# A change to a kernel

A Trainium2 kernel in Tile for eight cores. Each change is traced through the code before it is run; then its result is given, and at the end why.

## The inputs

From the reference program:

~~~python
D_MODEL = 2048
BATCH = 1
SEQ = 256
DEPTH = 1
D_MIX = D_MODEL
D_CONV = D_MIX // 2
CONV_GROUPS = 16
CONV_WIDTH = 3
D_MLSTM = D_MIX - D_CONV
MLSTM_HEADS = 4
MLSTM_HEAD_DIM = D_MLSTM // MLSTM_HEADS
MLSTM_CHUNK = 64
N_KEYS = 128
N_EXPERTS = N_KEYS * N_KEYS
PEER_HEADS = 8
PEER_TOPK = 16
D_KEY = 256
PEER_BLOCK = 128
EPS = 1e-6
D_IN_PROJ = 3 * D_CONV + 4 * D_MLSTM + 2 * MLSTM_HEADS
kernel_name = "hymba_conv_mlstm_peer_layer"
_drawn_inputs = setup_float32
def setup_float32(seed: int = 0) -> dict:
    key = jax.random.key(0)
    ks = jax.random.split(key, 16)
    f32 = jnp.float32
    nrm = lambda k, shape, s: jax.random.normal(k, shape, f32) * s
    x = jax.random.normal(ks[0], (BATCH, SEQ, D_MODEL), f32)
    norm_mix_g = 1.0 + nrm(ks[1], (DEPTH, D_MODEL), 0.02)
    w_in = nrm(ks[2], (DEPTH, D_MODEL, D_IN_PROJ), D_MODEL ** -0.5)
    b_igate = nrm(ks[3], (DEPTH, MLSTM_HEADS), 0.1)
    b_fgate = jnp.linspace(3.0, 6.0, MLSTM_HEADS, dtype=f32)[None, :] + nrm(ks[4], (DEPTH, MLSTM_HEADS), 0.1)
    conv_w = nrm(ks[5], (DEPTH, CONV_WIDTH, D_CONV), CONV_WIDTH ** -0.5)
    mlstm_norm_g = 1.0 + nrm(ks[6], (DEPTH, D_MLSTM), 0.02)
    w_out = nrm(ks[7], (DEPTH, D_MIX, D_MODEL), D_MIX ** -0.5)
    norm_ffn_g = 1.0 + nrm(ks[8], (DEPTH, D_MODEL), 0.02)
    w_query = nrm(ks[9], (DEPTH, D_MODEL, PEER_HEADS * D_KEY), D_MODEL ** -0.5)
    sub_keys_1 = nrm(ks[10], (DEPTH, N_KEYS, D_KEY // 2), (D_KEY // 2) ** -0.5)
    sub_keys_2 = nrm(ks[11], (DEPTH, N_KEYS, D_KEY // 2), (D_KEY // 2) ** -0.5)
    expert_u = nrm(ks[12], (DEPTH, N_EXPERTS, D_MODEL), D_MODEL ** -0.5)
    expert_v = nrm(ks[13], (DEPTH, N_EXPERTS, D_MODEL), PEER_HEADS ** -0.5)
    norm_final_g = 1.0 + nrm(ks[14], (D_MODEL,), 0.02)
    return {"x": x, "norm_mix_g": norm_mix_g, "w_in": w_in, "b_igate": b_igate,
            "b_fgate": b_fgate, "conv_w": conv_w, "mlstm_norm_g": mlstm_norm_g,
            "w_out": w_out, "norm_ffn_g": norm_ffn_g, "w_query": w_query,
            "sub_keys_1": sub_keys_1, "sub_keys_2": sub_keys_2, "expert_u": expert_u,
            "expert_v": expert_v, "norm_final_g": norm_final_g}
def setup_float32(seed=0):
    import zlib
    import numpy as np
    out = dict(_drawn_inputs(seed))
    spreads = {}
    factors = {'b_igate': 200.0, 'mlstm_norm_g': 11.384, 'norm_final_g': 21.516, 'norm_ffn_g': 11.915}
    for name, (base, spread) in spreads.items():
        noise = np.random.default_rng([zlib.crc32(name.encode()), seed]).standard_normal(out[name].shape)
        drawn = base * np.exp(spread * noise) if base else spread * noise
        out[name] = __import__('jax').numpy.asarray(drawn.astype(out[name].dtype))
    for name, factor in factors.items():
        out[name] = (out[name] * factor).astype(out[name].dtype)
    return out
def setup_inputs():
    return {k: jnp.asarray(v).astype(jnp.bfloat16) for k, v in setup_float32(0).items()}
~~~

## The kernel

This version passes the check below.

~~~python
from concourse import mybir, bass
from concourse.kernels.custom_comms.mesh import tile_mesh_allgather_device, tile_mesh_alltoall_device
from contextlib import ExitStack
RG = [list(range(8))]
ALL = ("core_a", "core_b", "hbm")
F32 = mybir.dt.float32
BF = mybir.dt.bfloat16
H = mybir.dt.float16
U32 = mybir.dt.uint32
ACT = mybir.ActivationFunctionType
ALU = mybir.AluOpType
AX = mybir.AxisListType
EPS = 1e-6
KB = 1024
def input_shard_spec():
    return {
        "norm_ffn_g": (None, ALL),
        "mlstm_norm_g": (None, ALL),
        "conv_w": (None, None, ALL),
        "b_igate": (None, ("core_a", "core_b")),
        "b_fgate": (None, ("core_a", "core_b")),
        "w_out": (None, None, ALL),
        "w_query": (None, None, ALL),
        "expert_u": (None, ALL, None),
        "expert_v": (None, ALL, None),
    }
def kernel(tc, ins, outs):
    nc = tc.nc
    V, A, G, T, S = nc.vector, nc.scalar, nc.gpsimd, nc.tensor, nc.sync
    def after(inst, first, sync):
        cls = mybir.DependencyClass.Sync if sync else mybir.DependencyClass.NoSync
        tc.add_manual_dep(inst.ins, first.ins.name, mybir.DependencyInfo(cls, mybir.DependencyReason.DATA), reason="order")
    with ExitStack() as st:
        pool = lambda n, **k: st.enter_context(tc.sbuf_pool(name=n, bufs=1, **k))
        UTp, RV, RU, R2, R3, RWO, RWQ, C = [pool(n) for n in ("UT", "RV", "RU", "R2", "R3", "RWO", "RWQ", "C")]
        ps = st.enter_context(tc.psum_pool(name="ps", bufs=8))
        def bank(name, tag="m", bufs=6):
            return ps.tile([128, 512], F32, name=name, tag=tag, bufs=bufs)
        pid = S.partition_id()
        x_in = ins["x"][0]
        x = [RV.tile([128, 2048], BF, name=f"x{t}", offset=(30 + 4 * t) * KB) for t in range(2)]
        for t in range(2):
            S.dma_start(out=x[t][:], in_=x_in[t * 128:(t + 1) * 128, :])
        rows = C.tile([32, 128], BF, name="rows")
        A.dma_start(out=rows[0:16, :], in_=ins["norm_mix_g"][0].rearrange("(k p) -> k p", p=128))
        A.dma_start(out=rows[16:18, :], in_=ins["norm_ffn_g"][0].rearrange("(k p) -> k p", p=128))
        A.dma_start(out=rows[18:19, :], in_=ins["mlstm_norm_g"][:, :])
        A.dma_start(out=rows[19:22, :], in_=ins["conv_w"][0])
        bias = C.tile([2, 1], BF, name="bias")
        A.dma_start(out=bias[0:1, :], in_=ins["b_igate"][:, :])
        A.dma_start(out=bias[1:2, :], in_=ins["b_fgate"][:, :])
        w_in = ins["w_in"][0].rearrange("(k p) c -> p k c", p=128)
        wg8 = RV.tile([128, 16, 8], BF, name="wg8", offset=28 * KB)
        S.dma_start(out=wg8[:], in_=w_in[:, :, 7168:7176])
        def wgrp(name, off, at, gate=None):
            t = RV.tile([128, 16, 128], BF, name=name, offset=at * KB)
            i = S.dma_start(out=t[:], in_=w_in[:, :, bass.ds(pid * 128 + off, 128)])
            if gate:
                gate(i)
            return t
        wq = wgrp("wq", 3072, 0)
        wk = wgrp("wk", 4096, 4)
        wv = wgrp("wv", 5120, 8)
        wcx = wgrp("wcx", 0, 16)
        wcc = wgrp("wcc", 2048, 20)
        sk = C.tile([128, 2, 128], BF, name="sk")
        A.dma_start(out=sk[:, 0], in_=ins["sub_keys_1"][0])
        A.dma_start(out=sk[:, 1], in_=ins["sub_keys_2"][0])
        idf = C.tile([128, 128], F32, name="idf")
        idb = C.tile([128, 128], BF, name="idb")
        onef = C.tile([128, 128], F32, name="onef")
        oneh = C.tile([128, 128], H, name="oneh")
        oneb = C.tile([128, 128], BF, name="oneb")
        V.memset(onef[:], 1.0)
        V.memset(oneh[:], 1.0)
        mhalf = C.tile([128, 2], F32, name="mhalf")
        V.memset(mhalf[:], -0.5)
        V.memset(oneb[:], 1.0)
        warm = C.tile([128, 1], F32, name="warm")
        A.preload_act_table_set("natural_log_exp_and_others")
        G.affine_select(out=idf[:], in_=onef[:], pattern=[[-1, 128]], compare_op=ALU.is_equal, fill=0.0,
                        base=0, channel_multiplier=1)
        V.tensor_copy(idb[:], idf[:])
        iota = C.tile([128, 128], H, name="iota")
        G.iota(iota[:], pattern=[[1, 128]], base=0, channel_multiplier=0, allow_small_or_imprecise_dtypes=True)
        cap = C.tile([128, 256], F32, name="cap")
        G.memset(cap[:], 0.0)
        G.affine_select(out=cap[:], in_=cap[:], pattern=[[1, 256]], compare_op=ALU.is_ge, fill=-1e30,
                        base=0, channel_multiplier=-1)
        sel = C.tile([128, 16], BF, name="sel")
        selt = C.tile([128, 16], F32, name="selt")
        V.tensor_reduce(out=selt[:], in_=idf[:].rearrange("p (r a) -> p a r", a=16), op=ALU.add, axis=AX.X)
        V.tensor_copy(sel[:], selt[:])
        i16 = C.tile([128, 16, 16], F32, name="i16")
        G.iota(i16[:], pattern=[[0, 16], [1, 16]], base=0, channel_multiplier=0, allow_small_or_imprecise_dtypes=True)
        wb = bank("wb", "t", 2)
        for i in range(24):
            T.matmul(wb[:, 0:128], lhsT=oneb[:], rhs=oneb[:], start=True, stop=True)
        colp = bank("colp", "t", 2)
        col = C.tile([128, 32], F32, name="col")
        colpb = colp[:].bitcast(BF)
        T.transpose(colpb[:, 0:22], rows[0:22, :], idb[0:22, 0:22])
        V.tensor_copy(col[:, 0:22], colpb[:, 0:22])
        gmix, gffn, gml, cw = col[:, 0:16], col[:, 16:18], col[:, 18:19], col[:, 19:22]
        junk = RV.tile([128, 2048], BF, name="junk", offset=46 * KB)
        ss = C.tile([128, 2], F32, name="ss")
        A.activation(junk[:], x[0][:], ACT.Square, accum_out=ss[:, 0:1])
        junk2 = R3.tile([128, 2048], BF, name="junk2", offset=0)
        V.scalar_tensor_tensor(out=junk2[:], in0=x[1][:], scalar=1.0, in1=x[1][:], op0=ALU.mult, op1=ALU.mult,
                               accum_out=ss[:, 1:2])
        rs = C.tile([128, 2], F32, name="rs")
        def rsqrt(out, in_, scale, tmp):
            V.tensor_scalar(out=tmp, in0=in_, scalar1=scale, scalar2=EPS, op0=ALU.mult, op1=ALU.add)
            G.tensor_tensor(out=out, in0=tmp, in1=mhalf[0:tmp.shape[0], 0:tmp.shape[1]], op=ALU.pow)
        tmp2 = C.tile([128, 2], F32, name="tmp2")
        rsqrt(rs[:], ss[:], 1.0 / 2048, tmp2[:])
        dg = C.tile([128, 2, 128], H, name="dg")
        for t in range(2):
            V.tensor_scalar(out=dg[:, t], in0=idf[:], scalar1=rs[:, t:t + 1], scalar2=None, op0=ALU.mult)
        xnT = RV.tile([128, 16, 256], H, name="xnT", offset=38 * KB)
        for k in range(0, 16, 2):
            b = bank(f"xp{k}")
            for j in range(2):
                for t in range(2):
                    o = j * 256 + t * 128
                    T.matmul(b[:, o:o + 128], lhsT=x[t][:, (k + j) * 128:(k + j + 1) * 128], rhs=dg[:, t], start=True, stop=True)
            b3 = b[:].rearrange("p (j f) -> p j f", j=2)
            if (k // 2) % 2 == 0:
                V.tensor_tensor(out=xnT[:, k:k + 2, :], in0=b3, in1=gmix[:, k:k + 2].unsqueeze(2).broadcast_to([128, 2, 256]), op=ALU.mult)
            else:
                for j in range(2):
                    A.activation(xnT[:, k + j, :], b3[:, j], ACT.Copy, scale=gmix[:, k + j:k + j + 1])
        def bcast_tok(colv, nm):
            d2 = C.tile([128, 2, 128], F32, name="d2" + nm, tag="d2")
            for t in range(2):
                V.tensor_scalar(out=d2[:, t], in0=idf[:], scalar1=colv[:, t:t + 1], scalar2=None, op0=ALU.mult)
            b = bank("bc" + nm)
            T.matmul(b[:, 0:256], lhsT=onef[:], rhs=d2[:].rearrange("p a b -> p (a b)"), start=True, stop=True)
            return b[:, 0:256]
        noff = [0]
        def scr(name, shape=(128, 256), dt=F32):
            n = 1
            for q in shape[1:]:
                n *= q
            by = (n * mybir.dt.size(dt) + 31) // 32 * 32
            t = R2.tile(list(shape), dt, name=name, offset=noff[0])
            noff[0] += by
            assert noff[0] <= 24832, noff[0]
            return t
        selr = scr("selr", (2, 2, 128))
        V.tensor_copy(selr[:], idf[0:2, 0:2].unsqueeze(2).broadcast_to([2, 2, 128]))
        pv = V.partition_id()
        wg = C.tile([128, 16, 2], BF, name="wg")
        for i in range(2):
            V.tensor_copy(wg[:, :, i:i + 1], wg8[:, :, bass.ds((pv // 2) + 4 * i, 1)])
        gp = bank("gp")
        for k in range(16):
            T.matmul(gp[0:2, 0:256], lhsT=wg[:, k], rhs=xnT[:, k], start=k == 0, stop=k == 15)
        biasf = C.tile([2, 1], F32, name="biasf")
        V.tensor_copy(biasf[:], bias[:])
        gsb = scr("gsb", (2, 256))
        V.tensor_scalar(out=gsb[:], in0=gp[0:2, 0:256], scalar1=biasf[:, 0:1], scalar2=None, op0=ALU.add)
        gb = bank("gb")
        for i in range(2):
            T.matmul(gb[:, i * 256:(i + 1) * 256], lhsT=selr[:, i], rhs=gsb[:], start=True, stop=True)
        ib, fb = gb[:, 0:256], gb[:, 256:512]
        def proj(w, b, o):
            for k in range(16):
                T.matmul(b[:, o:o + 256], lhsT=w[:, k], rhs=xnT[:, k], start=k == 0, stop=k == 15)
        qk = RV.tile([128, 2, 256], H, name="qk", offset=29 * KB)
        qkp = bank("qkp")
        proj(wq, qkp, 0)
        proj(wk, qkp, 256)
        A.activation(qk[:, 0], qkp[:, 0:256], ACT.Copy)
        V.tensor_scalar(out=qk[:, 1], in0=qkp[:, 256:512], scalar1=1.0 / 16, scalar2=None, op0=ALU.mult)
        QK = RV.tile([128, 8, 512], H, name="QK", offset=50 * KB)
        tile_mesh_allgather_device(tc, QK[:], qk[:].rearrange("p a b -> p (a b)"), "R p f -> S p R f", replica_groups=RG, stream="a")
        vp = bank("vp")
        for l in range(2):
            for k in range(16):
                T.matmul(vp[:, l * 128:(l + 1) * 128], lhsT=xnT[:, k, l * 128:(l + 1) * 128], rhs=wv[:, k], start=k == 0, stop=k == 15)
        vs = scr("vs", (128, 2, 128), H)
        vsi = A.activation(vs[:], vp[:, 0:256].rearrange("p (l f) -> p l f", l=2), ACT.Copy)
        def gated(inst):
            after(inst, vsi, True)
        wcb = wgrp("wcb", 1024, 24, gated)
        wo = wgrp("wo", 6144, 12, gated)
        xown = C.tile([128, 2, 256], BF, name="xown")
        S.dma_start(out=xown[:], in_=x_in.rearrange("(t p) c -> p t c", p=128)[:, :, bass.ds(pid * 256, 256)])
        wout = RWO.tile([128, 16, 256], BF, name="wout", offset=0)
        S.dma_start(out=wout[:], in_=ins["w_out"][0].rearrange("(k p) c -> p k c", p=128))
        VG = RV.tile([128, 8, 256], H, name="VG", offset=58 * KB)
        tile_mesh_allgather_device(tc, VG[:], vs[:].rearrange("p a b -> p (a b)"), "R p f -> S p R f", replica_groups=RG, stream="b")
        lf = scr("lf")
        t1 = scr("t1")
        A.activation(t1[:], fb, ACT.Abs)
        A.activation(t1[:], t1[:], ACT.Exp, scale=-1.0)
        A.activation(t1[:], t1[:], ACT.Ln, bias=1.0)
        V.scalar_tensor_tensor(out=lf[:], in0=fb, scalar=0.0, in1=t1[:], op0=ALU.min, op1=ALU.subtract)
        Bc = scr("Bc")
        V.tensor_tensor_scan(out=Bc[:], data0=onef[:, 0:1].broadcast_to([128, 256]), data1=lf[:], initial=0.0, op0=ALU.mult, op1=ALU.add)
        av = scr("av")
        V.tensor_tensor(out=av[:], in0=ib, in1=Bc[:], op=ALU.subtract)
        Mx = scr("Mx")
        V.tensor_tensor_scan(out=Mx[:], data0=av[:], data1=av[:], initial=0.0, op0=ALU.max, op1=ALU.max)
        acol = C.tile([128, 2], F32, name="acol")
        t2 = scr("t2", (128, 128))
        for l in range(2):
            V.scalar_tensor_tensor(out=t2[:], in0=av[:, l * 128:(l + 1) * 128], scalar=1.0, in1=idf[:], op0=ALU.mult,
                                   op1=ALU.mult, accum_out=acol[:, l:l + 1])
        D = scr("D", (128, 384))
        V.scalar_tensor_tensor(out=D[:, 0:256], in0=Mx[:], scalar=acol[:, 0:1], in1=cap[:], op0=ALU.subtract, op1=ALU.min, reverse0=True)
        V.scalar_tensor_tensor(out=D[:, 256:384], in0=Mx[:, 128:256], scalar=acol[:, 1:2], in1=cap[:, 0:128], op0=ALU.subtract, op1=ALU.min, reverse0=True)
        A.activation(D[:], D[:], ACT.Exp)
        em = scr("em")
        V.tensor_tensor(out=em[:], in0=Bc[:], in1=Mx[:], op=ALU.add)
        A.activation(em[:], em[:], ACT.Exp, scale=-1.0)
        op_ = bank("op")
        proj(wo, op_, 0)
        sg = scr("sg")
        V.tensor_scalar(out=sg[:], in0=op_[:, 0:256], scalar1=-1.0, scalar2=40.0, op0=ALU.mult, op1=ALU.min)
        A.activation(sg[:], sg[:], ACT.Exp)
        A.activation(sg[:], sg[:], ACT.Ln, bias=1.0)
        qks = scr("qks", (128, 2, 512), H)
        V.tensor_copy(qks[:], QK[:, bass.ds((pv // 2) * 2, 2), :])
        vo = scr("vo", (128, 1, 256), H)
        V.tensor_copy(vo[:], VG[:, bass.ds((pv // 2) * 2 + (pv + 1) % 2, 1), :])
        sp = bank("sp")
        for l in range(2):
            o = 256 if l else 0
            n = 128 if l else 256
            for h in range(2):
                T.matmul(sp[:, o:o + n], lhsT=qks[:, h, 256 + l * 128:256 + (l + 1) * 128], rhs=qks[:, h, l * 128:256], start=h == 0, stop=h == 1)
        SD = scr("SD", (128, 384), H)
        V.tensor_tensor(out=SD[:], in0=sp[:, 0:384], in1=D[:], op=ALU.mult)
        hp = bank("hp")
        for v in range(2):
            w0, w1 = (vs[:, 0], vs[:, 1]) if v == 0 else (vo[:, 0, 0:128], vo[:, 0, 128:256])
            T.matmul(hp[:, v * 256:(v + 1) * 256], lhsT=w0, rhs=SD[:, 0:256], start=True, stop=False)
            T.matmul(hp[:, v * 256 + 128:(v + 1) * 256], lhsT=w1, rhs=SD[:, 256:384], start=False, stop=True)
        np_ = bank("np")
        T.matmul(np_[:, 0:256], lhsT=oneh[:], rhs=SD[:, 0:256], start=True, stop=False)
        T.matmul(np_[:, 128:256], lhsT=oneh[:], rhs=SD[:, 256:384], start=False, stop=True)
        den = scr("den")
        V.scalar_tensor_tensor(out=den[:], in0=np_[:, 0:256], scalar=-1.0, in1=em[:], op0=ALU.mult, op1=ALU.max)
        V.tensor_tensor(out=den[:], in0=np_[:, 0:256], in1=den[:], op=ALU.max)
        V.tensor_scalar(out=den[:], in0=den[:], scalar1=1e12, scalar2=1e-3, op0=ALU.min, op1=ALU.mult)
        V.tensor_tensor(out=den[:], in0=den[:], in1=den[:], op=ALU.mult)
        sq = scr("sq", (128, 2, 256), BF)
        A.activation(sq[:], hp[:].rearrange("p (v f) -> p v f", v=2), ACT.Square)
        mp = bank("mp")
        for v in range(2):
            T.matmul(mp[:, 0:256], lhsT=oneb[:], rhs=sq[:, v], start=v == 0, stop=v == 1)
        fs = scr("fs")
        V.scalar_tensor_tensor(out=fs[:], in0=mp[:, 0:256], scalar=1.0 / 256, in1=den[:], op0=ALU.mult, op1=ALU.add)
        A.activation(fs[:], fs[:], ACT.Ln)
        V.scalar_tensor_tensor(out=fs[:], in0=fs[:], scalar=-0.5, in1=sg[:], op0=ALU.mult, op1=ALU.subtract)
        A.activation(fs[:], fs[:], ACT.Exp)
        mT = C.tile([128, 256], H, name="mT")
        V.scalar_tensor_tensor(out=mT[:], in0=hp[:, 0:256], scalar=gml, in1=fs[:], op0=ALU.mult, op1=ALU.mult)
        cxp, ccp = bank("cxp"), bank("cxp")
        proj(wcx, cxp, 0)
        proj(wcc, cxp, 256)
        proj(wcb, ccp, 0)
        cx = scr("cx")
        A.copy(cx[:], cxp[:, 0:256])
        cu = scr("cu", (128, 258))
        V.memset(cu[:, 0:2], 0.0)
        V.tensor_tensor(out=cu[:, 2:258], in0=cxp[:, 256:512], in1=cx[:], op=ALU.mult)
        cy = scr("cy")
        V.tensor_scalar(out=cy[:], in0=cu[:, 0:256], scalar1=cw[:, 0:1], scalar2=None, op0=ALU.mult)
        V.scalar_tensor_tensor(out=cy[:], in0=cu[:, 1:257], scalar=cw[:, 1:2], in1=cy[:], op0=ALU.mult, op1=ALU.add)
        V.scalar_tensor_tensor(out=cy[:], in0=cu[:, 2:258], scalar=cw[:, 2:3], in1=cy[:], op0=ALU.mult, op1=ALU.add)
        cT = C.tile([128, 256], H, name="cT")
        V.tensor_tensor(out=cT[:], in0=ccp[:, 0:256], in1=cy[:], op=ALU.mult)
        sm = C.tile([128, 2], F32, name="sm")
        V.tensor_scalar(out=sm[:], in0=rs[:], scalar1=1.0, scalar2=None, op0=ALU.min)
        ssq = C.tile([128, 2], F32, name="ssq")
        V.scalar_tensor_tensor(out=ssq[:], in0=sm[:], scalar=EPS, in1=sm[:], op0=ALU.mult, op1=ALU.mult)
        sbc = C.tile([128, 256], F32, name="sbc")
        A.copy(sbc[:], bcast_tok(sm, "s"))
        skT = C.tile([128, 2, 128], BF, name="skT")
        skp = bank("skp", "t", 2)
        skpb = skp[:].bitcast(BF)
        for i in range(2):
            T.transpose(skpb[:, i * 128:(i + 1) * 128], sk[:, i], idb[:])
        V.tensor_copy(skT[:], skpb[:, 0:256].rearrange("p (a b) -> p a b", a=2))
        A1 = R3.tile([128, 16, 256], H, name="A1", offset=0)
        tile_mesh_allgather_device(tc, A1[:, 0:8], cT[:], "R p f -> S p R f", replica_groups=RG, stream="a")
        tile_mesh_allgather_device(tc, A1[:, 8:16], mT[:], "R p f -> S p R f", replica_groups=RG, stream="b")
        xm = [bank(f"xm{c}") for c in range(2)]
        for c in range(2):
            for t in range(2):
                T.matmul(xm[c][:, t * 128:(t + 1) * 128], lhsT=xown[:, t, c * 128:(c + 1) * 128], rhs=idb[:], start=t == 0, stop=False)
            for k in range(8):
                T.matmul(xm[c][:, 0:256], lhsT=wout[:, k, c * 128:(c + 1) * 128], rhs=A1[:, k], start=False, stop=False)
        x2 = R2.tile([128, 2, 256], F32, name="x2", offset=16640)
        x2s = R2.tile([128, 2, 256], F32, name="x2s", offset=16640 + 2048)
        x2q = R2.tile([128, 2, 256], BF, name="x2q", offset=16640 + 4096)
        A2 = [R2.tile([128, 8, 260], H, name=f"A2{c}", offset=c * 4160) for c in range(2)]
        e1 = None
        for c in range(2):
            for k in range(8, 16):
                mm = T.matmul(xm[c][:, 0:256], lhsT=wout[:, k, c * 128:(c + 1) * 128], rhs=A1[:, k], start=False, stop=k == 15)
                e1 = e1 or mm
            pay = C.tile([128, 260], H, name=f"pay{c}")
            V.tensor_tensor(out=x2s[:, c], in0=xm[c][:, 0:256], in1=sbc[:], op=ALU.mult)
            A.copy(x2[:, c], xm[c][:, 0:256])
            A.activation(x2q[:, c], x2s[:, c], ACT.Square)
            V.tensor_scalar(out=pay[:, 0:256], in0=x2s[:, c], scalar1=gffn[:, c:c + 1], scalar2=None, op0=ALU.mult)
            s2p = bank("s2p")
            for t in range(2):
                T.matmul(s2p[:, t:t + 1], lhsT=x2q[:, c, t * 128:(t + 1) * 128], rhs=oneb[:, 0:1], start=True, stop=True)
            V.tensor_copy(pay[:, 256:260].bitcast(F32), s2p[:, 0:2])
            tile_mesh_allgather_device(tc, A2[c][:].bitcast(U32), pay[:].bitcast(U32), "R p f -> S p R f", replica_groups=RG, stream="ab"[c])
        wqry = RWQ.tile([128, 16, 256], BF, name="wqry", offset=0)
        after(S.dma_start(out=wqry[:], in_=ins["w_query"][0].rearrange("(k p) c -> p k c", p=128)), e1, True)
        qp = [bank(f"qp{h}") for h in range(2)]
        q0 = None
        for c in range(2):
            for h in range(2):
                for r in range(8):
                    mm = T.matmul(qp[h][:, 0:256], lhsT=wqry[:, 2 * r + c, h * 128:(h + 1) * 128], rhs=A2[c][:, r, 0:256],
                                  start=c == 0 and r == 0, stop=c == 1 and r == 7)
            q0 = mm
        ssr = C.tile([128, 2, 2], F32, name="ssr")
        for c in range(2):
            V.tensor_reduce(out=ssr[:, c], in_=A2[c][:, :, 256:260].bitcast(F32).rearrange("p r t -> p t r"), op=ALU.add, axis=AX.X)
        ss2 = C.tile([128, 2], F32, name="ss2")
        V.tensor_tensor(out=ss2[:], in0=ssr[:, 0], in1=ssr[:, 1], op=ALU.add)
        e2 = V.scalar_tensor_tensor(out=ss2[:], in0=ss2[:], scalar=1.0 / 2048, in1=ssq[:], op0=ALU.mult, op1=ALU.add)
        r2 = C.tile([128, 2], F32, name="r2")
        G.tensor_tensor(out=r2[:], in0=ss2[:], in1=mhalf[:], op=ALU.pow)
        rbc = R2.tile([128, 256], F32, name="rbc", offset=16640 + 5120)
        rbh = C.tile([128, 256], H, name="rbh")
        rb = bcast_tok(r2, "r")
        V.tensor_copy(rbh[:], rb)
        A.copy(rbc[:], rb)
        q2T = R3.tile([128, 2, 256], H, name="q2T", offset=6 * KB)
        for h in range(2):
            V.tensor_tensor(out=q2T[:, h], in0=qp[h][:, 0:256], in1=rbc[:], op=ALU.mult)
        xn2 = R2.tile([128, 16, 256], H, name="xn2", offset=8448)
        for c in range(2):
            for r in range(0, 8, 2):
                V.tensor_tensor(out=xn2[:, c * 8 + r:c * 8 + r + 2], in0=A2[c][:, r:r + 2, 0:256],
                                in1=rbh[:].unsqueeze(1).broadcast_to([128, 2, 256]), op=ALU.mult)
        scp = bank("scp")
        sc3 = scp[:].rearrange("p (g n) -> p g n", g=4)
        for t in range(2):
            for h in range(2):
                T.matmul(sc3[:, 2 * t + h], lhsT=q2T[:, h, t * 128:(t + 1) * 128], rhs=skT[:, h], start=True, stop=True)
        xt = bank("xt")
        for t in range(2):
            for c in range(2):
                T.transpose(xt[:, t * 256 + c * 128:t * 256 + (c + 1) * 128], x2[:, c, t * 128:(t + 1) * 128], idf[:])
        x2t = RV.tile([128, 2, 256], BF, name="x2t", offset=62 * KB)
        A.copy(x2t[:], xt[:].rearrange("p (t f) -> p t f", t=2))
        x2tok = [RWO.tile([16, 8, 256], BF, name=f"x2tok{t}", offset=4 * KB * t) for t in range(2)]
        for t in range(2):
            tile_mesh_alltoall_device(tc, x2tok[t][:], x2t[:, t], "R (S a) c -> S a R c", replica_groups=RG, stream="c")
        rep = R3.tile([128, 4, 128], F32, name="rep", offset=0)
        v16 = C.tile([128, 4, 16], F32, name="v16")
        x16 = C.tile([128, 4, 16], U32, name="x16")
        for g in range(4):
            V.max(v16[:, g, 0:8], sc3[:, g])
            V.max_index(x16[:, g, 0:8], v16[:, g, 0:8], sc3[:, g])
            V.match_replace(rep[:, g], v16[:, g, 0:8], sc3[:, g], -3.0e38)
            V.max(v16[:, g, 8:16], rep[:, g])
            V.max_index(x16[:, g, 8:16], v16[:, g, 8:16], rep[:, g])
        xf = C.tile([128, 4, 16], F32, name="xf")
        V.tensor_copy(xf[:], x16[:])
        cand = R3.tile([128, 2, 16, 16], F32, name="cand", offset=2 * KB)
        cand2 = R3.tile([128, 2, 256], F32, name="cand2", offset=4 * KB)
        sc = C.tile([128, 2, 16], F32, name="sc")
        ci = C.tile([128, 2, 16], U32, name="ci")
        for t in range(2):
            V.tensor_tensor(out=cand[:, t], in0=v16[:, 2 * t].unsqueeze(2).broadcast_to([128, 16, 16]),
                            in1=v16[:, 2 * t + 1].unsqueeze(1).broadcast_to([128, 16, 16]), op=ALU.add)
            cf = cand[:, t].rearrange("p a b -> p (a b)")
            V.max(sc[:, t, 0:8], cf)
            V.max_index(ci[:, t, 0:8], sc[:, t, 0:8], cf)
            V.match_replace(cand2[:, t], sc[:, t, 0:8], cf, -3.0e38)
            V.max(sc[:, t, 8:16], cand2[:, t])
            V.max_index(ci[:, t, 8:16], sc[:, t, 8:16], cand2[:, t])
        D3 = C.tile([128, 2, 3, 16], F32, name="D3")
        se = C.tile([128, 2, 16], F32, name="se")
        V.tensor_tensor(out=se[:], in0=sc[:], in1=sc[:, :, 0:1].broadcast_to([128, 2, 16]), op=ALU.subtract)
        ge = C.tile([128, 2, 16], F32, name="ge")
        A.activation(ge[:], se[:], ACT.Exp)
        ab = C.tile([128, 2, 2, 16], U32, name="ab")
        abf = C.tile([128, 2, 2, 16], F32, name="abf")
        V.tensor_scalar(out=ab[:, :, 0], in0=ci[:], scalar1=4, scalar2=None, op0=ALU.logical_shift_right)
        V.tensor_scalar(out=ab[:, :, 1], in0=ci[:], scalar1=15, scalar2=None, op0=ALU.bitwise_and)
        V.tensor_copy(abf[:], ab[:])
        eq = [R3.tile([128, 16, 16], F32, name=f"eq{i}", offset=(6 + i) * KB) for i in range(2)]
        for t in range(2):
            for i in range(2):
                e = eq[i]
                V.tensor_tensor(out=e[:], in0=i16[:], in1=abf[:, t, i].unsqueeze(2).broadcast_to([128, 16, 16]), op=ALU.is_equal)
                V.tensor_tensor(out=e[:], in0=e[:], in1=xf[:, 2 * t + i].unsqueeze(1).broadcast_to([128, 16, 16]), op=ALU.mult)
                V.tensor_reduce(out=D3[:, t, i], in_=e[:], op=ALU.add, axis=AX.X)
        gz = C.tile([128, 2], F32, name="gz")
        V.tensor_reduce(out=gz[:], in_=ge[:], op=ALU.add, axis=AX.X)
        V.reciprocal(gz[:], gz[:])
        V.tensor_tensor(out=D3[:, :, 2], in0=ge[:], in1=gz[:].unsqueeze(2).broadcast_to([128, 2, 16]), op=ALU.mult)
        ut = [UTp.tile([128, 16, 128], BF, name=f"ut{e}") for e in range(16)]
        un, und = [], []
        for e in range(16):
            t = RU.tile([128, 2048], BF, name=f"un{e}", offset=(e % 4) * 4 * KB)
            i = S.dma_start(out=t[:], in_=ins["expert_u"][0, e * 128:(e + 1) * 128, :])
            if 1 <= e < 4:
                after(i, e1, True)
            if e >= 4:
                after(i, e2, True)
            un.append(t)
            und.append(i)
        act = R2.tile([128, 16, 256], H, name="act", offset=16640)
        apm = []
        def act_pair(e):
            for ee in (e, e + 1):
                for h in range(2):
                    b = bank("up", "t", 2)
                    bb = b[:].bitcast(BF)
                    for k in range(8):
                        T.transpose(bb[:, k * 128:(k + 1) * 128], un[ee][:, (h * 8 + k) * 128:(h * 8 + k + 1) * 128], idb[:])
                    o = ut[ee][:, h * 8:(h + 1) * 8].rearrange("p k e -> p (k e)")
                    if ee < 4 and h == 0:
                        V.tensor_copy(o, bb)
                    else:
                        A.activation(o, bb, ACT.Copy)
            b = bank("ap")
            for j in range(2):
                for c in range(2):
                    for r in range(8):
                        mm = T.matmul(b[:, j * 256:(j + 1) * 256], lhsT=ut[e + j][:, 2 * r + c], rhs=xn2[:, c * 8 + r],
                                      start=c == 0 and r == 0, stop=c == 1 and r == 7)
                apm.append(mm)
            A.activation(act[:, e:e + 2], b[:].rearrange("p (j f) -> p j f", j=2), ACT.Gelu)
        for e in range(0, 6, 2):
            act_pair(e)
        T3 = R3.tile([16, 3, 256], H, name="T3", offset=0)
        for f in range(3):
            b = bank("t3")
            for t in range(2):
                after(T.transpose(b[0:16, t * 128:(t + 1) * 128], D3[:, t, f], idf[:]), apm[-1], False)
            V.tensor_copy(T3[:, f], b[0:16, 0:256])
        P3 = C.tile([128, 3, 32], H, name="P3")
        tile_mesh_alltoall_device(tc, P3[:], T3[:], "R k f (S t) -> S (R k) f t", replica_groups=RG, stream="a")
        P3f = C.tile([128, 3, 32], F32, name="P3f")
        e3 = V.tensor_copy(P3f[:], P3[:])
        vv, vd = [], []
        vin = ins["expert_v"][0].rearrange("(e p) c -> p e c", p=128)
        for d in range(4):
            t = RV.tile([128, 16, 512], BF, name=f"vv{d}", offset=d * 16 * KB)
            for g in range(4):
                i = S.dma_start(out=t[:, 4 * g:4 * g + 4], in_=vin[:, 4 * g:4 * g + 4, d * 512:(d + 1) * 512])
                n = len(vd)
                if n == 0:
                    after(i, e2, True)
                elif n < 8:
                    after(i, vd[n - 1], True)
                else:
                    after(i, vd[n - 2], True)
                    if n == 8:
                        after(i, e3, True)
                vd.append(i)
            vv.append(t)
        Gs = R3.tile([128, 128, 32], H, name="Gs", offset=0)
        def dense(j):
            ob = R2.tile([128, 4, 128], H, name=f"ob{j}", offset=(j % 4) * 2 * KB)
            oa = R2.tile([128, 4, 128], H, name=f"oa{j}", offset=(j % 4) * 2 * KB + KB)
            b = bank("gg")
            for u in range(4):
                tk = 4 * j + u
                V.tensor_scalar(out=ob[:, u], in0=iota[:], scalar1=P3f[:, 1, tk:tk + 1], scalar2=None, op0=ALU.is_equal)
                V.tensor_scalar(out=oa[:, u], in0=iota[:], scalar1=P3f[:, 0, tk:tk + 1], scalar2=P3f[:, 2, tk:tk + 1], op0=ALU.is_equal, op1=ALU.mult)
                mm = T.matmul(b[:, u * 128:(u + 1) * 128], lhsT=ob[:, u], rhs=oa[:, u], start=True, stop=True)
                after(mm, apm[-1], False)
            A.activation(Gs[:, :, 4 * j:4 * j + 4], b[:].rearrange("p (u i) -> p i u", u=4), ACT.Copy)
        act_pair(6)
        for n in range(4):
            act_pair(8 + 2 * n)
            if n < 2:
                for j in range(4):
                    dense(4 * n + j)
        Gr = RWQ.tile([128, 8, 16, 32], H, name="Gr", offset=0)
        tile_mesh_alltoall_device(tc, Gr[:].rearrange("p r i t -> p r (i t)"), Gs[:].rearrange("p (s i) t -> p s (i t)", s=8), replica_groups=RG, stream="a")
        for i in range(16):
            V.tensor_tensor(out=act[:, i].rearrange("p (r t) -> p r t", r=8), in0=act[:, i].rearrange("p (r t) -> p r t", r=8),
                            in1=Gr[:, :, i], op=ALU.mult)
        gfin = R3.tile([16, 2048], BF, name="gfin", offset=0)
        S.dma_start(out=gfin[:], in_=ins["norm_final_g"][:].unsqueeze(0).broadcast_to([16, 2048]))
        zz, FF = {}, {}
        for t in range(2):
            zz[t] = (RU.tile([16, 4, 512], F32, name=f"z{t}", offset=0), RU.tile([16, 2048], BF, name=f"Fo{t}", offset=(8 + 4 * t) * KB),
                     C.tile([16, 4], F32, name=f"zs{t}"))
        def consume(t, d, YR, dep):
            z, Fo, zs = zz[t]
            zb = bank("zb")
            mm = T.matmul(zb[0:16, :], lhsT=sel[:], rhs=YR[:], start=True, stop=True)
            if dep is not None:
                after(mm, dep, False)
            V.tensor_tensor(out=z[:, d], in0=zb[0:16, :], in1=x2tok[t][:, 2 * d:2 * d + 2].rearrange("p a b -> p (a b)"), op=ALU.add)
            zj = R3.tile([16, 512], BF, name=f"zj{t}{d}", offset=(4 + d) * KB)
            A.activation(zj[:], z[:, d], ACT.Square, accum_out=zs[:, d:d + 1])
            V.tensor_tensor(out=z[:, d], in0=z[:, d], in1=gfin[:, d * 512:(d + 1) * 512], op=ALU.mult)
            if d == 3:
                zr = C.tile([16, 1], F32, name=f"zr{t}")
                V.tensor_reduce(out=zr[:], in_=zs[:], op=ALU.add, axis=AX.X)
                zt = C.tile([16, 1], F32, name=f"zt{t}")
                rsqrt(zr[:], zr[:], 1.0 / 2048, zt[:])
                V.tensor_scalar(out=Fo[:, 0:1024], in0=z[:, 0:2].rearrange("p a b -> p (a b)"), scalar1=zr[:, 0:1], scalar2=None, op0=ALU.mult)
                A.activation(Fo[:, 1024:2048], z[:, 2:4].rearrange("p a b -> p (a b)"), ACT.Copy, scale=zr[:, 0:1])
                F = R2.tile([128, 2048], BF, name=f"F{t}", offset=4 * t * KB)
                tile_mesh_allgather_device(tc, F[:], Fo[:], "R a c -> S (R a) c", replica_groups=RG, stream="c")
                S.dma_start(out=outs[0][0, t * 128:(t + 1) * 128, :], in_=F[:])
        pend = []
        for t in range(2):
            for d in range(4):
                n = (t * 4 + d) % 4
                b = bank("yp")
                for i in range(16):
                    mm = T.matmul(b[:], lhsT=act[:, i, t * 128:(t + 1) * 128], rhs=vv[d][:, i], start=i == 0, stop=i == 15)
                if len(pend) == 2:
                    consume(*pend.pop(0), mm)
                Y = R2.tile([128, 512], BF, name=f"Y{t}{d}", offset=8448 + n * KB)
                V.tensor_copy(Y[:, 0:256], b[:, 0:256])
                A.activation(Y[:, 256:512], b[:, 256:512], ACT.Copy)
                YR = R2.tile([128, 512], BF, name=f"YR{t}{d}", offset=8448 + (4 + n) * KB)
                tile_mesh_alltoall_device(tc, YR[:], Y[:], "R (S a) c -> S (R a) c", replica_groups=RG, stream="ab"[d % 2])
                pend.append((t, d, YR))
        for q in pend:
            consume(*q, None)
~~~

## The check

Each version is built for the chip and then run in the instruction-level simulator with its race detector on. The run must end, and the outputs must be finite and agree with the reference within bounds. A version can fail by a data race, a semaphore race, a deadlock, NaN or inf, wrong values, a read of memory that it has not written, or a refusal by the build. The simulator fills memory that was never written with NaN and refuses most reads of bytes that still belong to an earlier tile. Tile gives a tile its slot at its first write; tiles of one tag take their slots in the order in which the code first writes them, while other ready work may be reordered; a deadlock over slots is found when the kernel is built. The race detector takes semaphore waits and drains, with what follows from them, as order. Queue order serves between TensorE's matmuls and transposes, except in the row-tile case below; on another engine it does not order a compute instruction's write after an earlier compute instruction's read, whatever the distance. It also counts as data races, when nothing orders them, two engines on one PSUM bank and 32-partition quadrant, reads included; two matmuls from different row tiles of one tiling mode into one bank and quadrant; and two Pool instructions in which different Q7 cores both read or both write the same 16 partitions, the cores being counted from each operand's start partition. A wait on an engine's compute instruction covers its earlier compute instructions. Most reads of SBUF or PSUM bytes last written under another tensor's name are refused, padding included.

## Change 1, to the kernel above

~~~diff
--- before.py
+++ after.py
@@ -41,14 +41,12 @@
         x = [RV.tile([128, 2048], BF, name=f"x{t}", offset=(30 + 4 * t) * KB) for t in range(2)]
         for t in range(2):
             S.dma_start(out=x[t][:], in_=x_in[t * 128:(t + 1) * 128, :])
-        rows = C.tile([32, 128], BF, name="rows")
-        A.dma_start(out=rows[0:16, :], in_=ins["norm_mix_g"][0].rearrange("(k p) -> k p", p=128))
-        A.dma_start(out=rows[16:18, :], in_=ins["norm_ffn_g"][0].rearrange("(k p) -> k p", p=128))
-        A.dma_start(out=rows[18:19, :], in_=ins["mlstm_norm_g"][:, :])
-        A.dma_start(out=rows[19:22, :], in_=ins["conv_w"][0])
+        A.preload_act_table_set("natural_log_exp_and_others")
+        rowa = C.tile([16, 128], BF, name="rowa")
+        A.dma_start(out=rowa[:], in_=ins["norm_mix_g"][0].rearrange("(k p) -> k p", p=128))
         bias = C.tile([2, 1], BF, name="bias")
-        A.dma_start(out=bias[0:1, :], in_=ins["b_igate"][:, :])
-        A.dma_start(out=bias[1:2, :], in_=ins["b_fgate"][:, :])
+        G.dma_start(out=bias[0:1, :], in_=ins["b_igate"][:, :])
+        G.dma_start(out=bias[1:2, :], in_=ins["b_fgate"][:, :])
         w_in = ins["w_in"][0].rearrange("(k p) c -> p k c", p=128)
         wg8 = RV.tile([128, 16, 8], BF, name="wg8", offset=28 * KB)
         S.dma_start(out=wg8[:], in_=w_in[:, :, 7168:7176])
@@ -61,11 +59,8 @@
         wq = wgrp("wq", 3072, 0)
         wk = wgrp("wk", 4096, 4)
         wv = wgrp("wv", 5120, 8)
+        wo = wgrp("wo", 6144, 12)
         wcx = wgrp("wcx", 0, 16)
-        wcc = wgrp("wcc", 2048, 20)
-        sk = C.tile([128, 2, 128], BF, name="sk")
-        A.dma_start(out=sk[:, 0], in_=ins["sub_keys_1"][0])
-        A.dma_start(out=sk[:, 1], in_=ins["sub_keys_2"][0])
         idf = C.tile([128, 128], F32, name="idf")
         idb = C.tile([128, 128], BF, name="idb")
         onef = C.tile([128, 128], F32, name="onef")
@@ -76,8 +71,6 @@
         mhalf = C.tile([128, 2], F32, name="mhalf")
         V.memset(mhalf[:], -0.5)
         V.memset(oneb[:], 1.0)
-        warm = C.tile([128, 1], F32, name="warm")
-        A.preload_act_table_set("natural_log_exp_and_others")
         G.affine_select(out=idf[:], in_=onef[:], pattern=[[-1, 128]], compare_op=ALU.is_equal, fill=0.0,
                         base=0, channel_multiplier=1)
         V.tensor_copy(idb[:], idf[:])
@@ -93,21 +86,32 @@
         V.tensor_copy(sel[:], selt[:])
         i16 = C.tile([128, 16, 16], F32, name="i16")
         G.iota(i16[:], pattern=[[0, 16], [1, 16]], base=0, channel_multiplier=0, allow_small_or_imprecise_dtypes=True)
+        rowb = C.tile([8, 128], BF, name="rowb")
+        G.dma_start(out=rowb[0:2, :], in_=ins["norm_ffn_g"][0].rearrange("(k p) -> k p", p=128))
+        G.dma_start(out=rowb[2:3, :], in_=ins["mlstm_norm_g"][:, :])
+        G.dma_start(out=rowb[3:6, :], in_=ins["conv_w"][0])
+        sk = C.tile([128, 2, 128], BF, name="sk")
+        G.dma_start(out=sk[:, 0], in_=ins["sub_keys_1"][0])
+        G.dma_start(out=sk[:, 1], in_=ins["sub_keys_2"][0])
         wb = bank("wb", "t", 2)
         for i in range(24):
             T.matmul(wb[:, 0:128], lhsT=oneb[:], rhs=oneb[:], start=True, stop=True)
-        colp = bank("colp", "t", 2)
-        col = C.tile([128, 32], F32, name="col")
-        colpb = colp[:].bitcast(BF)
-        T.transpose(colpb[:, 0:22], rows[0:22, :], idb[0:22, 0:22])
-        V.tensor_copy(col[:, 0:22], colpb[:, 0:22])
-        gmix, gffn, gml, cw = col[:, 0:16], col[:, 16:18], col[:, 18:19], col[:, 19:22]
+        def columns(rows, n, nm):
+            p = bank("colp" + nm, "t", 2)[:].bitcast(BF)
+            T.transpose(p[:, 0:n], rows[0:n, :], idb[0:n, 0:n])
+            c = C.tile([128, n], F32, name="col" + nm)
+            V.tensor_copy(c[:], p[:, 0:n])
+            return c
+        gmix = columns(rowa, 16, "a")
         junk = RV.tile([128, 2048], BF, name="junk", offset=46 * KB)
         ss = C.tile([128, 2], F32, name="ss")
+        ssh = C.tile([128, 1], F32, name="ssh")
         A.activation(junk[:], x[0][:], ACT.Square, accum_out=ss[:, 0:1])
-        junk2 = R3.tile([128, 2048], BF, name="junk2", offset=0)
-        V.scalar_tensor_tensor(out=junk2[:], in0=x[1][:], scalar=1.0, in1=x[1][:], op0=ALU.mult, op1=ALU.mult,
+        junk2 = R3.tile([128, 1024], BF, name="junk2", offset=0)
+        V.scalar_tensor_tensor(out=junk2[:], in0=x[1][:, 0:1024], scalar=1.0, in1=x[1][:, 0:1024], op0=ALU.mult, op1=ALU.mult,
                                accum_out=ss[:, 1:2])
+        A.activation(junk[:, 0:1024], x[1][:, 1024:2048], ACT.Square, accum_out=ssh[:])
+        V.tensor_tensor(out=ss[:, 1:2], in0=ss[:, 1:2], in1=ssh[:], op=ALU.add)
         rs = C.tile([128, 2], F32, name="rs")
         def rsqrt(out, in_, scale, tmp):
             V.tensor_scalar(out=tmp, in0=in_, scalar1=scale, scalar2=EPS, op0=ALU.mult, op1=ALU.add)
@@ -183,14 +187,18 @@
         vsi = A.activation(vs[:], vp[:, 0:256].rearrange("p (l f) -> p l f", l=2), ACT.Copy)
         def gated(inst):
             after(inst, vsi, True)
+        wcc = wgrp("wcc", 2048, 20, gated)
         wcb = wgrp("wcb", 1024, 24, gated)
-        wo = wgrp("wo", 6144, 12, gated)
         xown = C.tile([128, 2, 256], BF, name="xown")
-        S.dma_start(out=xown[:], in_=x_in.rearrange("(t p) c -> p t c", p=128)[:, :, bass.ds(pid * 256, 256)])
+        gated(S.dma_start(out=xown[:], in_=x_in.rearrange("(t p) c -> p t c", p=128)[:, :, bass.ds(pid * 256, 256)]))
         wout = RWO.tile([128, 16, 256], BF, name="wout", offset=0)
-        S.dma_start(out=wout[:], in_=ins["w_out"][0].rearrange("(k p) c -> p k c", p=128))
+        gated(S.dma_start(out=wout[:], in_=ins["w_out"][0].rearrange("(k p) c -> p k c", p=128)))
         VG = RV.tile([128, 8, 256], H, name="VG", offset=58 * KB)
         tile_mesh_allgather_device(tc, VG[:], vs[:].rearrange("p a b -> p (a b)"), "R p f -> S p R f", replica_groups=RG, stream="b")
+        op_ = bank("op")
+        proj(wo, op_, 0)
+        cxp = bank("cxp")
+        proj(wcx, cxp, 0)
         lf = scr("lf")
         t1 = scr("t1")
         A.activation(t1[:], fb, ACT.Abs)
@@ -215,8 +223,6 @@
         em = scr("em")
         V.tensor_tensor(out=em[:], in0=Bc[:], in1=Mx[:], op=ALU.add)
         A.activation(em[:], em[:], ACT.Exp, scale=-1.0)
-        op_ = bank("op")
-        proj(wo, op_, 0)
         sg = scr("sg")
         V.tensor_scalar(out=sg[:], in0=op_[:, 0:256], scalar1=-1.0, scalar2=40.0, op0=ALU.mult, op1=ALU.min)
         A.activation(sg[:], sg[:], ACT.Exp)
@@ -257,9 +263,10 @@
         V.scalar_tensor_tensor(out=fs[:], in0=fs[:], scalar=-0.5, in1=sg[:], op0=ALU.mult, op1=ALU.subtract)
         A.activation(fs[:], fs[:], ACT.Exp)
         mT = C.tile([128, 256], H, name="mT")
-        V.scalar_tensor_tensor(out=mT[:], in0=hp[:, 0:256], scalar=gml, in1=fs[:], op0=ALU.mult, op1=ALU.mult)
-        cxp, ccp = bank("cxp"), bank("cxp")
-        proj(wcx, cxp, 0)
+        colb = columns(rowb, 6, "b")
+        gffn, cw = colb[:, 0:2], colb[:, 3:6]
+        V.scalar_tensor_tensor(out=mT[:], in0=hp[:, 0:256], scalar=colb[:, 2:3], in1=fs[:], op0=ALU.mult, op1=ALU.mult)
+        ccp = bank("ccp")
         proj(wcc, cxp, 256)
         proj(wcb, ccp, 0)
         cx = scr("cx")
@@ -277,7 +284,7 @@
         V.tensor_scalar(out=sm[:], in0=rs[:], scalar1=1.0, scalar2=None, op0=ALU.min)
         ssq = C.tile([128, 2], F32, name="ssq")
         V.scalar_tensor_tensor(out=ssq[:], in0=sm[:], scalar=EPS, in1=sm[:], op0=ALU.mult, op1=ALU.mult)
-        sbc = C.tile([128, 256], F32, name="sbc")
+        sbc = R2.tile([128, 256], F32, name="sbc", offset=16640 + 7168)
         A.copy(sbc[:], bcast_tok(sm, "s"))
         skT = C.tile([128, 2, 128], BF, name="skT")
         skp = bank("skp", "t", 2)
@@ -292,7 +299,7 @@
         for c in range(2):
             for t in range(2):
                 T.matmul(xm[c][:, t * 128:(t + 1) * 128], lhsT=xown[:, t, c * 128:(c + 1) * 128], rhs=idb[:], start=t == 0, stop=False)
-            for k in range(8):
+            for k in range(8, 16):
                 T.matmul(xm[c][:, 0:256], lhsT=wout[:, k, c * 128:(c + 1) * 128], rhs=A1[:, k], start=False, stop=False)
         x2 = R2.tile([128, 2, 256], F32, name="x2", offset=16640)
         x2s = R2.tile([128, 2, 256], F32, name="x2s", offset=16640 + 2048)
@@ -300,8 +307,8 @@
         A2 = [R2.tile([128, 8, 260], H, name=f"A2{c}", offset=c * 4160) for c in range(2)]
         e1 = None
         for c in range(2):
-            for k in range(8, 16):
-                mm = T.matmul(xm[c][:, 0:256], lhsT=wout[:, k, c * 128:(c + 1) * 128], rhs=A1[:, k], start=False, stop=k == 15)
+            for k in range(8):
+                mm = T.matmul(xm[c][:, 0:256], lhsT=wout[:, k, c * 128:(c + 1) * 128], rhs=A1[:, k], start=False, stop=k == 7)
                 e1 = e1 or mm
             pay = C.tile([128, 260], H, name=f"pay{c}")
             V.tensor_tensor(out=x2s[:, c], in0=xm[c][:, 0:256], in1=sbc[:], op=ALU.mult)
@@ -322,7 +329,7 @@
                 for r in range(8):
                     mm = T.matmul(qp[h][:, 0:256], lhsT=wqry[:, 2 * r + c, h * 128:(h + 1) * 128], rhs=A2[c][:, r, 0:256],
                                   start=c == 0 and r == 0, stop=c == 1 and r == 7)
-            q0 = mm
+            q0 = q0 or mm
         ssr = C.tile([128, 2, 2], F32, name="ssr")
         for c in range(2):
             V.tensor_reduce(out=ssr[:, c], in_=A2[c][:, :, 256:260].bitcast(F32).rearrange("p r t -> p t r"), op=ALU.add, axis=AX.X)
@@ -331,19 +338,11 @@
         e2 = V.scalar_tensor_tensor(out=ss2[:], in0=ss2[:], scalar=1.0 / 2048, in1=ssq[:], op0=ALU.mult, op1=ALU.add)
         r2 = C.tile([128, 2], F32, name="r2")
         G.tensor_tensor(out=r2[:], in0=ss2[:], in1=mhalf[:], op=ALU.pow)
-        rbc = R2.tile([128, 256], F32, name="rbc", offset=16640 + 5120)
-        rbh = C.tile([128, 256], H, name="rbh")
-        rb = bcast_tok(r2, "r")
-        V.tensor_copy(rbh[:], rb)
-        A.copy(rbc[:], rb)
         q2T = R3.tile([128, 2, 256], H, name="q2T", offset=6 * KB)
-        for h in range(2):
-            V.tensor_tensor(out=q2T[:, h], in0=qp[h][:, 0:256], in1=rbc[:], op=ALU.mult)
-        xn2 = R2.tile([128, 16, 256], H, name="xn2", offset=8448)
-        for c in range(2):
-            for r in range(0, 8, 2):
-                V.tensor_tensor(out=xn2[:, c * 8 + r:c * 8 + r + 2], in0=A2[c][:, r:r + 2, 0:256],
-                                in1=rbh[:].unsqueeze(1).broadcast_to([128, 2, 256]), op=ALU.mult)
+        V.tensor_copy(q2T[:, 0], qp[0][:, 0:256])
+        A.copy(q2T[:, 1], qp[1][:, 0:256])
+        rbc = C.tile([128, 256], F32, name="rbc")
+        A.copy(rbc[:], bcast_tok(r2, "r"))
         scp = bank("scp")
         sc3 = scp[:].rearrange("p (g n) -> p g n", g=4)
         for t in range(2):
@@ -386,7 +385,8 @@
         se = C.tile([128, 2, 16], F32, name="se")
         V.tensor_tensor(out=se[:], in0=sc[:], in1=sc[:, :, 0:1].broadcast_to([128, 2, 16]), op=ALU.subtract)
         ge = C.tile([128, 2, 16], F32, name="ge")
-        A.activation(ge[:], se[:], ACT.Exp)
+        for t in range(2):
+            A.activation(ge[:, t], se[:, t], ACT.Exp, scale=r2[:, t:t + 1])
         ab = C.tile([128, 2, 2, 16], U32, name="ab")
         abf = C.tile([128, 2, 2, 16], F32, name="abf")
         V.tensor_scalar(out=ab[:, :, 0], in0=ci[:], scalar1=4, scalar2=None, op0=ALU.logical_shift_right)
@@ -408,36 +408,43 @@
         for e in range(16):
             t = RU.tile([128, 2048], BF, name=f"un{e}", offset=(e % 4) * 4 * KB)
             i = S.dma_start(out=t[:], in_=ins["expert_u"][0, e * 128:(e + 1) * 128, :])
-            if 1 <= e < 4:
-                after(i, e1, True)
-            if e >= 4:
-                after(i, e2, True)
+            after(i, e1 if e == 0 else q0, True)
             un.append(t)
             und.append(i)
         act = R2.tile([128, 16, 256], H, name="act", offset=16640)
-        apm = []
-        def act_pair(e):
-            for ee in (e, e + 1):
-                for h in range(2):
-                    b = bank("up", "t", 2)
-                    bb = b[:].bitcast(BF)
-                    for k in range(8):
-                        T.transpose(bb[:, k * 128:(k + 1) * 128], un[ee][:, (h * 8 + k) * 128:(h * 8 + k + 1) * 128], idb[:])
-                    o = ut[ee][:, h * 8:(h + 1) * 8].rearrange("p k e -> p (k e)")
-                    if ee < 4 and h == 0:
-                        V.tensor_copy(o, bb)
-                    else:
-                        A.activation(o, bb, ACT.Copy)
-            b = bank("ap")
-            for j in range(2):
-                for c in range(2):
-                    for r in range(8):
-                        mm = T.matmul(b[:, j * 256:(j + 1) * 256], lhsT=ut[e + j][:, 2 * r + c], rhs=xn2[:, c * 8 + r],
-                                      start=c == 0 and r == 0, stop=c == 1 and r == 7)
-                apm.append(mm)
-            A.activation(act[:, e:e + 2], b[:].rearrange("p (j f) -> p j f", j=2), ACT.Gelu)
-        for e in range(0, 6, 2):
-            act_pair(e)
+        apm, apb = [], []
+        def upose(e):
+            for h in range(2):
+                b = bank("up", "t", 2)
+                bb = b[:].bitcast(BF)
+                for k in range(8):
+                    m = T.transpose(bb[:, k * 128:(k + 1) * 128], un[e][:, (h * 8 + k) * 128:(h * 8 + k + 1) * 128], idb[:])
+                    if len(apm) > 0:
+                        after(m, apm[-1], False)
+                o = ut[e][:, h * 8:(h + 1) * 8].rearrange("p k e -> p (k e)")
+                if h == 0 and (e < 2 or e > 10):
+                    V.tensor_copy(o, bb)
+                else:
+                    A.activation(o, bb, ACT.Copy)
+        def act_one(e):
+            if e < 15:
+                upose(e + 1)
+            if e % 2 == 0:
+                apb.append(bank("ap"))
+            b = apb[-1]
+            j = e % 2
+            for c in range(2):
+                for r in range(8):
+                    mm = T.matmul(b[:, j * 256:(j + 1) * 256], lhsT=ut[e][:, 2 * r + c], rhs=A2[c][:, r, 0:256],
+                                  start=c == 0 and r == 0, stop=c == 1 and r == 7)
+            apm.append(mm)
+            if j == 1:
+                b3 = b[:].rearrange("p (j f) -> p j f", j=2)
+                V.tensor_tensor(out=b3, in0=b3, in1=rbc[:].unsqueeze(1).broadcast_to([128, 2, 256]), op=ALU.mult)
+                A.activation(act[:, e - 1:e + 1], b3, ACT.Gelu)
+        upose(0)
+        for e in range(5):
+            act_one(e)
         T3 = R3.tile([16, 3, 256], H, name="T3", offset=0)
         for f in range(3):
             b = bank("t3")
@@ -467,8 +474,8 @@
             vv.append(t)
         Gs = R3.tile([128, 128, 32], H, name="Gs", offset=0)
         def dense(j):
-            ob = R2.tile([128, 4, 128], H, name=f"ob{j}", offset=(j % 4) * 2 * KB)
-            oa = R2.tile([128, 4, 128], H, name=f"oa{j}", offset=(j % 4) * 2 * KB + KB)
+            ob = R2.tile([128, 4, 128], H, name=f"ob{j}", offset=8448 + (j % 4) * 2 * KB)
+            oa = R2.tile([128, 4, 128], H, name=f"oa{j}", offset=8448 + (j % 4) * 2 * KB + KB)
             b = bank("gg")
             for u in range(4):
                 tk = 4 * j + u
@@ -477,12 +484,10 @@
                 mm = T.matmul(b[:, u * 128:(u + 1) * 128], lhsT=ob[:, u], rhs=oa[:, u], start=True, stop=True)
                 after(mm, apm[-1], False)
             A.activation(Gs[:, :, 4 * j:4 * j + 4], b[:].rearrange("p (u i) -> p i u", u=4), ACT.Copy)
-        act_pair(6)
-        for n in range(4):
-            act_pair(8 + 2 * n)
-            if n < 2:
-                for j in range(4):
-                    dense(4 * n + j)
+        for e in range(5, 16):
+            act_one(e)
+            if 7 <= e < 15:
+                dense(e - 7)
         Gr = RWQ.tile([128, 8, 16, 32], H, name="Gr", offset=0)
         tile_mesh_alltoall_device(tc, Gr[:].rearrange("p r i t -> p r (i t)"), Gs[:].rearrange("p (s i) t -> p s (i t)", s=8), replica_groups=RG, stream="a")
         for i in range(16):
~~~

### Trace

1. Hunks in order.
 - `rows` splits into `rowa` [16,128] and `rowb` [8,128]. The bias, `rowb` and `sk` loads move to Pool, and the table preload moves up.
 - `wo` loads early. `wcc`, `xown` and `wout` become gated on `vsi`. `warm` goes.
 - `columns` makes two transposes with tag "t".
 - The square of `x[1]` is halved between V and A, with new `ssh`.
 - `proj(wo)` and `proj(wcx)` move up; bank `ccp` is opened alone.
 - `sbc` moves to R2 at 23808.
 - The `xm` loops swap k 8..15 with 0..7.
 - `q0` keeps the first matmul.
 - `rbh` and `xn2` go, `rbc` moves to C, `q2T` is unscaled, and `Exp` gets `scale=r2`.
 - `un` gates change. `act_pair` becomes `upose`/`act_one`, reading `A2` and scaling in PSUM. `ob`/`oa` move to 8448.

2. Who writes the parameter columns? `rowa` rows 0..15 come from one DMA. `rowb[0:2]`, `[2:3]`, `[3:6]` come from three, and the transpose reads `rows[0:6]`, all written. `columns(rowb, 6, "b")` gives columns 0..1 gffn, 2 gml, 3..5 cw, which matches `colb[:, 0:2]`, `colb[:, 2:3]` and `colb[:, 3:6]`. Both transposes write BF from BF at even counts, 16 and 6, starting at offset 0. The Trainium skill's PSUM page says such a transpose writes pairs of 2-byte slots, so an even unit-step count lands properly. Names and bytes agree.

3. Are the Pool DMAs legal? They are plain copies in one dtype, DRAM to SBUF, and each destination is a whole tile or a partition slice of one. Tile places the waits for `biasf`, the transposes of `sk` and those of `rowb`. Closed.

4. Does `junk` race? A writes all of `junk` from `x[0]`, then `junk[:, 0:1024]` again. This is a tracked write-after-write in one tile, so Tile orders it. `junk` is at 46..50 KB and `xnT` at 38..46 KB: disjoint. V writes `ss[:, 1:2]`, A writes `ssh`, and V adds both: 1024 + 1024 = 2048 columns, each counted once.

5. Early weights: `wo` occupies RV 12..16 KB, `wcc` 20..24 and `wcb` 24..28, while `wg8` starts at 28 and `x` at 30. No overlap. `gated` is defined before its first new use. `vsi` needs `wv`, which is ungated, so no gate waits on itself.

6. Tag "m" with six banks, in first-write order after the eight `xp` banks: gp, gb, qkp, vp, op, cxp, sp, hp, np, mp, ccp, bcs, xm0, xm1. `cxp` now stays open until `cu`. At `mp` the open banks are at most cxp, hp, np and mp. Taken as a ring, bcs would reuse cxp's bank. Does that close a cycle? `proj(wcc, cxp, 256)`, `cx` and `cu` precede `bcast_tok(sm, "s")` and do not need it, so no. The second `start` in `cxp` clears bits of a finished group, not its data, by the PSUM page's rule, so columns 0..255 survive.

7. Is `sbc` over live bytes? Scr sums: selr 1024, gsb 2048, vs 2560, lf 3584, t1 4608, Bc 5632, av 6656, Mx 7680, t2 8192, D 9728, em 10752, sg 11776, qks 13824, vo 14336, SD 15104, den 16128, sq 17152, fs 18176, cx 19200, cu 20256, cy 21280. `sbc` spans 23808..24832, and `x2q` ends at 21760. Only `act` (16640..24832) covers it, and `act` is first written after `x2s` has used `sbc`. No conflict.

8. The `xm` swap: identity at t=0 starts, then t=1, k 8..15, and 0..7 with stop at k=7. All sixteen k are used once. `e1` is the first k=0 matmul; the DMAs it gates do not feed it. Closed.

9. Is dropping the scale before top-k right? `r2` is positive and per token, on partitions of tile t, the same layout as `se[:, t]`. Both sub-scores scale equally, so ranks and indices hold, and `Exp(r2*(sc - sc0))` is the old softmax argument. Could fp16 `q2T` overflow? `pay` is x2 scaled by at most 1 and gffn near 12, so tens to hundreds; the queries have similar size, far below 65504. `q2T` at R3 6 KB follows the reads of `A1`. Values agree.

10. `act_one` by hand. First, `upose(0)` outside. e=0: `upose(1)`, bank ap opened, columns 0..255. e=1: `upose(2)`, columns 256..511, then V multiplies `b3` in place and A writes `act[:, 0:2]`. e=8: `upose(9)`, a new bank, half 0, then `dense(1)`. e=15: no upose, half 1, `act[:, 14:16]`. Every `ut` is written before use. lhsT `ut[e][:, 2r+c]` pairs with `A2[c][:, r]`, as `xn2[:, c*8+r]` did. `rbc` holds r2 per token in the free dimension and repeats over j.

11. Is the in-place multiply legal? It takes one PSUM input and one SBUF input, with an fp32 PSUM output. The skill bars a second PSUM input and narrow writes; neither occurs. V reads after both halves and A after V, through tracked dependencies on one bank.

12. Does `A2` outlive its bytes? It covers 0..8320 and is now read until e=15. `ob`/`oa` span 8448..16640, below `act` and above `A2`; the scr tiles there are finished. `F` at 0 and 4096 comes at the end, after all activation matmuls. Y and YR at 8448..16640 follow the dense tiles. Disjoint or later.

13. Can slots deadlock? Between ap(4) half 0 and half 1 come three t3 banks. They need D3, whose V chain needs no ap(4). Even as a ring, the t3 banks reuse earlier banks whose readers are all before. `up` transposes alternate two banks and are drained by A or V. un4 waits for `upose(0)`, and un13 for `upose(9)`, placed after `dense(0)`. `dense(0)` needs P3 from D3, which needs none of un13. The NoSync edges all point to earlier matmuls. `q0` is the last c=0 matmul and needs no `un`. No cycle appears.

14. C space: sbc −1024, rbh −512, rbc +1024, and the row tiles grow by about 256. Net shrink.

15. Weighing: no fault is met. The riskiest new access is the long-lived read `rhs=A2[c][:, r, 0:256]` beside the dense tiles, closed by `offset=8448 + (j % 4) * 2 * KB`. The in-place PSUM multiply comes next, closed by its single PSUM input. The collectives' internals are not printed, but their operands are of the same kind. The forecast is a pass.

Verdict before the run: it passes the check (chance of passing: 83 in 100).

### Result

The version passed the check.

## Why change 1 passed

A near version deadlocked:

~~~text
concourse.bass_interp.DeadlockException: Deadlock detected!
Tile F0_1832 (needed by I-1834, InstRemoteDMABroadcastHostgenTriggerAnt from custom_comms/mesh.py::135) is waiting for a slot of tag 'offset=0 bytes=4096 bufs=1 align_bytes=32' of pool 'R2' (bufs=1); live tiles on the bytes of that tag's free slots: A20_599.
Tile act_846 (needed by I-941, InstActivation from kernel.py::444) is waiting for a slot of tag 'offset=16640 bytes=8192 bufs=1 align_bytes=32' of pool 'R2' (bufs=1); live tiles on the bytes of that tag's free slots: rbc_694.
[cut]
~~~

From that version to this one:

~~~diff
--- before.py
+++ after.py
@@ -285,5 +285,5 @@
         ssq = C.tile([128, 2], F32, name="ssq")
         V.scalar_tensor_tensor(out=ssq[:], in0=sm[:], scalar=EPS, in1=sm[:], op0=ALU.mult, op1=ALU.mult)
-        sbc = C.tile([128, 256], F32, name="sbc")
+        sbc = R2.tile([128, 256], F32, name="sbc", offset=16640 + 7168)
         A.copy(sbc[:], bcast_tok(sm, "s"))
         skT = C.tile([128, 2, 128], BF, name="skT")
@@ -342,5 +342,5 @@
         V.tensor_copy(q2T[:, 0], qp[0][:, 0:256])
         A.copy(q2T[:, 1], qp[1][:, 0:256])
-        rbc = R2.tile([128, 256], F32, name="rbc", offset=16640 + 5120)
+        rbc = C.tile([128, 256], F32, name="rbc")
         A.copy(rbc[:], bcast_tok(r2, "r"))
         scp = bank("scp")
~~~

The riskiest place is the life of `rbc`. Change 1 makes it a long-lived operand: each odd `e` runs `V.tensor_tensor(out=b3, in0=b3, in1=rbc[:]...` just before `A.activation(act[:, e - 1:e + 1], b3, ACT.Gelu)`, so it is read until `e` = 15. `act` occupies R2 bytes 16640 to 24832 and is first written at `e` = 1. The line that keeps this right is `rbc = C.tile([128, 256], F32, name="rbc")`.

The near version had `rbc` in R2 at 16640+5120, that is 21760 to 22784, inside `act`. The message says so: `act_846` waits for a slot whose bytes hold `rbc_694`. The first Gelu needs `rbc` released, and the release needs the last multiply. That multiply cannot come: the eight `ap` tiles share six "m" banks, a bank is freed only after its Gelu, and every Gelu writes `act`. `F0_1832` waiting on `A20_599` follows, since later activation matmuls still read `A2`.

The rule, from the message and the check's text: a tile takes its slot at its first write, once the tiles written earlier on those bytes are released. In the kernel before change 1 the R2 place was safe because `rbc` was read only for `q2T`, before `act`. The near version failed at build, so no program existed.

On a chip. No chip run of this version is shown, and a pass in the simulator leaves that open.

The trace in hindsight. The forecast was right, but the trace never tested the deciding pair, `rbc` against `act`. Step 14 counts `rbc` in C as space only, step 12 asks about `A2`, and step 13 finds no cycle without naming `rbc`'s last read. Step 15 names `A2` as the riskiest access; the near run shows `rbc` was the place that breaks.

Two phrases are false. Step 3 calls each Pool load's destination "a whole tile or a partition slice of one", but `sk[:, 0]` and `sk[:, 1]` are slices of the free dimension over all 128 partitions; the loads are legal all the same. Step 1 says "`q0` keeps the first matmul". The assignment stands after the `h` loop, so `q0` is the c=0, h=1, r=7 matmul, as step 13 says. These sums of steps 7 and 12 hold on recount: scratch ends at 21280, `sbc` is 23808 to 24832, `dense` tiles are 8448 to 16640. The pass settles the bank-order doubt of steps 6 and 13 for this build.

To carry over. When a change turns a short-lived tile at a fixed offset into an operand of a later loop, check its last read against the first write of every tile on those bytes. If that first write lies inside the loop, the slot wait can close a cycle.
